# A change to a kernel

A Trainium2 kernel in Tile. Each change is traced through the code before it is run; then its result is given, and at the end why.

## The inputs

From the reference program:

~~~python
D_MODEL = 1024
BATCH = 1
SEQ = 256
DEPTH = 2
N_A_LAYERS = DEPTH // 2
N_B_LAYERS = DEPTH - N_A_LAYERS
PLE_DIM = 256
SSM_DIM = D_MODEL
SSM_GROUP_DIM = 16
SSM_GROUPS = SSM_DIM // SSM_GROUP_DIM
SSM_STATE = 64
SSM_CHUNK = 128
N_HEADS = 8
HEAD_DIM = 64
Q_BLOCK = 128
REL_BUCKETS = 32
REL_MAX_EXACT = REL_BUCKETS // 2
REL_MAX_DIST = 128
D_FF = 2816
CONV_WIDTH = 3
NEG_INF = -1e30
EPS = 1e-6
A_HEADS = 8
A_KV_HEADS = 2
A_WIDTH = A_HEADS * HEAD_DIM
A_KV_WIDTH = A_KV_HEADS * HEAD_DIM
IDX_HEADS = 4
IDX_DIM = 64
IDX_SCALE = (IDX_HEADS * IDX_DIM) ** -0.5
TOPK_MAX = 256
POOL_WINDOWS = (2, 4, 8, 16)
POOL_GROUP = 128
POOL_WIDTH = POOL_GROUP * len(POOL_WINDOWS)
EVEN_MIX_WIDTH = A_WIDTH + POOL_WIDTH
EVEN_IN_COLS = A_WIDTH + 2 * A_KV_WIDTH + IDX_HEADS * IDX_DIM + IDX_DIM + IDX_HEADS + POOL_WIDTH
C_HEADS = 16
C_WIDTH = C_HEADS * HEAD_DIM
D_FF_2 = -(-8 * D_MODEL // (3 * 256)) * 256
N_EVEN = (DEPTH + 1) // 2
N_ODD = DEPTH // 2
def setup_inputs(seed=0):
    out = dict(first_inputs(seed))
    for name, value in second_inputs(seed + 1).items():
        if name != "x":
            out[name + "_2"] = value
    return out
def setup_inputs(seed=0):
    import zlib
    import numpy as np
    out = dict(_drawn_inputs(seed))
    spreads = {}
    factors = {'ssm_norm': 3.835,
     'ssm_lambda_re': 8.0,
     'lambda_q1': 3.418,
     'lambda_k1': 4.62,
     'lambda_q2': 2.94,
     'lambda_k2': 4.326,
     'ple_norm': 3.691,
     'ev_q_norm_g_2': 8.0,
     'ev_k_norm_g_2': 8.0}
    for name, (base, spread) in spreads.items():
        noise = np.random.default_rng([zlib.crc32(name.encode()), seed]).standard_normal(out[name].shape)
        drawn = base * np.exp(spread * noise) if base else spread * noise
        out[name] = __import__('jax').numpy.asarray(drawn.astype(out[name].dtype))
    for name, factor in factors.items():
        out[name] = (out[name] * factor).astype(out[name].dtype)
    return out
~~~

## The kernel

This version passes the check below. Parts that the changes do not touch are left out, as marked.

~~~python
import heapq
import math
import numpy as np
import concourse.bass as bass
import concourse.tile as tile
from concourse import mybir
F32 = mybir.dt.float32
F32R = mybir.dt.float32r
I32 = mybir.dt.int32
AF = mybir.ActivationFunctionType
ALU = mybir.AluOpType
AX = mybir.AxisListType
PSUM = bass.MemoryType.PSUM
DRAM = bass.MemoryType.DRAM
P = 128
E = mybir.EngineType
T = 256
KD = 8
NFF = 22
EPS = 1e-6
NEG = -1e30
GONE = -3.0e38
LAM_INIT = 0.8 - 0.6 * math.exp(-0.3)
WEIGHTS = []
def tiles_fm(w, order=None):
    k, n = w.shape
    t = w.reshape(k // P, P, n // P, P).transpose(2, 0, 1, 3)
    if order is not None:
        t = t[order]
    return t.reshape(-1, P, P)
def tiles_tm(w, wide):
    k, n = w.shape
    t = w.reshape(k // P, P, n // (P * wide), wide, P).transpose(2, 0, 3, 1, 4)
    return t.reshape(-1, P, P)
def pack(tl):
    n = tl.shape[0]
    return np.ascontiguousarray(tl.reshape(n // 16, 16, P, P).transpose(0, 2, 1, 3).reshape(n // 16, P, 2048))
def pair_order(n):
    return [i + o for i in range(n) for o in (0, n)]
KVQ = ([("k", 0), ("q", 0), ("v", 0)] + [(a, h) for h in (1, 2) for a in "kq"] + [("v", 1)]
       + [(a, h) for h in range(3, 8) for a in "kq"])
def kvq(k, v, q):
    src = {"k": tiles_fm(k).reshape(8, 8, P, P), "q": tiles_fm(q).reshape(8, 8, P, P),
           "v": tiles_tm(v, 4).reshape(2, 32, P, P)}
    return np.concatenate([src[a][i] for a, i in KVQ])
def w_arrays(d):
    out = {}
    out["w_in"] = tiles_fm(d["ssm_w_in"][0])
    out["w_glu"] = tiles_fm(d["ssm_w_glu"][0], pair_order(8))
    for i in range(2):
        out[f"w_up{i}"] = tiles_fm(d["ffn_w_up"][i], pair_order(NFF))
        out[f"w_down{i}"] = tiles_fm(d["ffn_w_down"][i])
        out[f"w_proj{i}"] = tiles_fm(d["ple_w_proj"][i])
        out[f"w_gate{i}"] = tiles_fm(d["ple_w_gate"][i])
    out["w_kvq"] = kvq(d["kv_w"][:, :1024], d["kv_w"][:, 1024:], d["attn_w_q"][0])
    out["w_o"] = tiles_fm(d["attn_w_o"][0])
    e = d["ev_w_in_2"][0]
    q, k, v, qi, ki, wi, u = np.split(e, [512, 640, 768, 1024, 1088, 1092], axis=1)
    z = np.zeros((1024, 124), e.dtype)
    q = q.reshape(1024, 2, 4, 64).transpose(0, 2, 1, 3).reshape(1024, 512)
    out["w_ev"] = np.concatenate([
        tiles_fm(qi), tiles_fm(np.concatenate([ki, ki], axis=1)),
        tiles_tm(np.concatenate([v, wi, z], axis=1), 2), tiles_fm(k), tiles_fm(q), tiles_fm(u, [3, 2, 1, 0])])
    o = d["ev_w_out_2"][0]
    oa = o[:512].reshape(2, 4, 64, 1024).transpose(1, 0, 2, 3).reshape(512, 1024)
    out["w_evo"] = tiles_fm(np.concatenate([oa, o[512:]], axis=0))
    s = d["od_w_qkv_2"][0]
    out["w_okvq"] = kvq(s[:, 1024:2048], s[:, 2048:], s[:, :1024])
    out["w_odo"] = tiles_fm(d["od_w_out_2"][0])
    for i in range(2):
        out[f"w_13{i}"] = tiles_fm(np.concatenate([d["ffn_w1_2"][i], d["ffn_w3_2"][i]], axis=1), pair_order(NFF))
        out[f"w_2{i}"] = tiles_fm(d["ffn_w2_2"][i])
    return {n: pack(t) for n, t in out.items()}
W_ORDER = ["w_glu", "w_up0", "w_down0", "w_proj0", "w_gate0", "w_kvq", "w_o",
           "w_up1", "w_down1", "w_proj1", "w_gate1", "w_ev", "w_evo", "w_130", "w_20",
           "w_okvq", "w_odo", "w_131", "w_21"]
def fm(v):
    return v.reshape(-1, P).T
def two(v):
    return np.concatenate([v, v])[:, None]
def vec_columns(d):
    cols = {}
# ... lines 83 to 101 left out
VEC_W = {"ssm_norm": 8, "ssm_d": 8, "kv_norm": 8, "attn_norm": 8}
# ... lines 103 to 107 left out
def offsets(widths):
    o, r = {}, 0
    for n, w in widths.items():
        o[n] = (r, w)
        r += w
    return o, r
VEC_O, VEC_N = offsets(VEC_W)
PRM_W = {"lr": 98, "li": 98, "ldt": 98, "lq": 128, "lk": 128}
PRM_O, PRM_N = offsets(PRM_W)
def ssm_params(d):
    def both(a):
        st = np.concatenate([a.T, a.T], axis=0)
        pr = a.reshape(32, 2, 64).transpose(1, 2, 0).reshape(P, 32)
        return np.concatenate([st, pr, np.zeros((P, 2), a.dtype)], axis=1)
# ... lines 122 to 132 left out
BUCKET_FROM = list(range(16)) + [16, 19, 21, 24, 27, 31, 35, 40, 46, 52, 59, 67, 77, 87, 99, 113]
CST_W = {"ident": 128, "ones": 128, "tri": 128, "gmask": 2, "blk2": 2, "sgn": 1, "iota": 32}
CST_O, CST_N = offsets(CST_W)
def constants():
    c = np.zeros((P, CST_N), np.float32)
    def put(n, a):
        o, w = CST_O[n]
        c[:, o:o + w] = a
# ... lines 141 to 169 left out
class Weights:
    def __init__(self, nc, aps):
        self.nc = nc
        self.blocks = []
        self.start = {}
        for n in W_ORDER:
            self.start[n] = 16 * len(self.blocks)
            self.blocks += [aps[n][j] for j in range(aps[n].shape[0])]
        self.raw, self.split = {}, {}
        self.next_raw, self.next_split = 0, 0
        self.limit = len(self.blocks)
    def pools(self, raw_pool, part_pool, raw_bufs, part_bufs):
        self.raw_pool, self.part_pool = raw_pool, part_pool
        self.raw_bufs, self.part_bufs = raw_bufs, part_bufs
    def fetch(self, src):
        raw = self.raw_pool.tile([P, 16, P], F32, tag="raw", name="wraw")
        self.nc.sync.dma_start(out=raw.rearrange("p a b -> p (a b)"), in_=src)
        return raw
    def divide(self):
# ... lines 189 to 193 left out
        hi = self.part_pool.tile([P, 8, P], F32R, tag="hi", name="whi")
        lo = self.part_pool.tile([P, 8, P], F32R, tag="lo", name="wlo")
# ... lines 196 to 201 left out
    def advance(self, h):
        while self.next_split <= min(h + self.part_bufs - 1, 2 * self.limit - 1):
            self.divide()
    def get(self, n, i, wide=1):
        t = self.start[n] + i
        h = t // 8
        while self.next_split <= h:
            self.divide()
        hi, lo = self.split[h]
        j = t % 8
        if wide == 1:
            return hi[:, j], lo[:, j]
        return (hi[:, j:j + wide].rearrange("p a b -> p (a b)"),
                lo[:, j:j + wide].rearrange("p a b -> p (a b)"))
    def done(self, n, i):
        h = (self.start[n] + i) // 8
        for old in [o for o in self.split if o < h]:
            del self.split[old]
        self.advance(h)
class Slots:
    def __init__(self, places):
        self.places, self.n = places, 0
    def tile(self, shape, dtype, tag, name):
        p, t = self.places[self.n % len(self.places)]
        self.n += 1
        return p.tile(shape, dtype, tag=t, name=name)
SLACK = dict(norm=2.0, k=2.0, head=2.0, choose=2.0, pair=2.0, win=2.0, stick=2.0)
class Flow:
    def __init__(self):
        self.t, self.q, self.n = 0.0, [], 0
    def go(self, gen, slack=2.0):
        try:
            d = next(gen)
        except StopIteration:
            return
        self.n += 1
        heapq.heappush(self.q, (self.t + slack * d, self.n, gen, slack))
    def pe(self, us):
        self.t += us
        while self.q and self.q[0][0] <= self.t:
            self.go(*heapq.heappop(self.q)[2:])
    def flush(self):
        while self.q:
            due, _, gen, slack = heapq.heappop(self.q)
            self.t = max(self.t, due)
            self.go(gen, slack)
def build(nc, tc, A, out, stop=None):
    from contextlib import ExitStack
    top = ExitStack()
    V, S, G, PE = nc.vector, nc.scalar, nc.gpsimd, nc.tensor
    pool = lambda name, bufs, **k: tc.tile_pool(name=name, bufs=bufs, **k)
    keep = top.enter_context(pool("keep", 1))
    actp = top.enter_context(pool("act", 2))
    smallp = top.enter_context(pool("small", 2))
# ... lines 256 to 258 left out
    def bank(p, tag):
        return p.tile([P, 512], F32, tag=tag, name=tag)
    mmbank = lambda: bank(pmm, "mm")
    scbank = lambda: bank(psc, "sc")
    sbank = lambda: bank(psc, "sc")
    x = keep.tile([P, KD, T], F32, name="xres")
    vec = keep.tile([P, VEC_N], F32, name="vec")
    cst = keep.tile([P, CST_N], F32, name="cst")
    def vcol(n, i=0):
        o, _ = VEC_O[n]
        return vec[:, o + i:o + i + 1]
    def con(n):
        o, w = CST_O[n]
        return cst[:, o:o + w]
    ident, ones, tri = con("ident"), con("ones"), con("tri")
    mhalf = keep.tile([P, 1], F32, name="mhalf")
    G.memset(mhalf, -0.5)
    lam = keep.tile([P, 1], F32, name="lam")
    W = Weights(nc, A)
    flow = Flow()
    def tmp(p, name, w=T):
        return p.tile([P, w], F32, tag=name, name=name)
    def parts(name, k=KD):
        hi = actp.tile([P, k, T], F32R, tag="ahi", name=name + "hi")
        lo = actp.tile([P, k, T], F32R, tag="alo", name=name + "lo")
        return hi, lo
    def split_to(hi, lo, src):
        S.copy(hi, src)
        V.tensor_sub(lo, src, hi)
    def inv_root(st, n, count, name, r2=None):
        ms = smallp.tile([P, n], F32, tag=name + "m", name=name + "m")
        if r2 is None:
            V.tensor_scalar(ms, st[:, 0:n], 1.0 / count, EPS, op0=ALU.mult, op1=ALU.add)
        else:
            h = n // 2
            for t in range(2):
                V.tensor_scalar(ms[:, t * h:t * h + h], st[:, t * h:t * h + h], r2[:, t:t + 1], EPS,
                                op0=ALU.mult, op1=ALU.add)
        rr = smallp.tile([P, n], F32, tag=name + "r", name=name + "r")
        G.tensor_tensor(rr, ms, mhalf.to_broadcast([P, n]), op=ALU.pow)
        return rr
    class Norm:
        def __init__(self, gains, name, native=None):
            self.gains = gains
            self.native = native
            self.h = [] if native is not None else [parts(name + str(i)) for i in range(len(gains))]
            self.acc = smallp.tile([P, T], F32, tag="sqacc", name="sqacc")
        def feed(self, k):
            if self.native is not None:
                S.activation(self.native[:, k], x[:, k], AF.Copy, scale=vcol(self.gains[0], k))
            for g, (hi, lo) in zip(self.gains, self.h):
                S.activation(hi[:, k], x[:, k], AF.Copy, scale=vcol(g, k))
                V.scalar_tensor_tensor(lo[:, k], x[:, k], vcol(g, k), hi[:, k], op0=ALU.mult, op1=ALU.subtract)
            if k == 0:
                S.activation(self.acc, x[:, k], AF.Square)
            else:
                sq = smallp.tile([P, T], F32, tag="sq", name="sq")
                S.activation(sq, x[:, k], AF.Square)
                G.tensor_tensor(self.acc, self.acc, sq, op=ALU.add)
            if k == KD - 1 and self.native is None:
                flow.go(self.chain(), SLACK["norm"])
        def chain(self):
            yield 1.9
            self.stats()
            flow.t += 0.35
            yield 1.9
            self.spread()
            flow.t += 0.25
        def stats(self):
            ps = sbank()
            for t in range(2):
                PE.matmul(ps[:, t:t + 1], self.acc[:, t * P:t * P + P], ones[:, 0:1], start=True, stop=True,
                          skip_group_check=True)
            self.rc = inv_root(ps, 2, 1024, "n")
        def spread(self):
            ps = sbank()
            for t in range(2):
                PE.transpose(ps[:, T + t * P:T + t * P + P], self.rc[:, t:t + 1].to_broadcast([P, P]), ident)
            self.rb = smallp.tile([P, T], F32, tag="rb", name="rb")
            V.tensor_copy(self.rb, ps[:, T:2 * T])
    def rb_of(n):
        while not hasattr(n, "rb"):
            flow.pe(0.1)
        return n.rb
    KSTEP = 0.327
    def prod3(ps, wh, wl, hi, lo, first, last):
        PE.matmul(ps, wh, hi, start=first, stop=False, skip_group_check=True)
        PE.matmul(ps, wh, lo, start=False, stop=False, skip_group_check=True)
        PE.matmul(ps, wl, hi, start=False, stop=last, skip_group_check=True)
        flow.pe(KSTEP)
    def mm(name, tiles, kt, h, order=None, hs=None):
        banks = [mmbank() for _ in tiles]
        order = order or list(range(kt))
        for j, k in enumerate(order):
            for j2, (t0, ps) in enumerate(zip(tiles, banks)):
                if hs is not None:
                    h = hs[j2]
                wh, wl = W.get(name, t0 + k)
                prod3(ps[:, :T], wh, wl, h[0][:, k], h[1][:, k], j == 0, j == kt - 1)
        W.done(name, tiles[-1] + kt)
        return banks
    def mm_tm(name, tile0, kt, h, wide):
        banks = [mmbank(), mmbank()]
        for k in range(kt):
            wh, wl = W.get(name, tile0 + k * wide, wide)
            for t, ps in enumerate(banks):
                ps = ps[:, :wide * P]
                ah, al = [q[:, k, t * P:t * P + P] for q in h]
                PE.matmul(ps, ah, wh, start=k == 0, stop=False, skip_group_check=True)
                PE.matmul(ps, ah, wl, start=False, stop=False, skip_group_check=True)
                PE.matmul(ps, al, wh, start=False, stop=k == kt - 1, skip_group_check=True)
                flow.pe(KSTEP * wide / 2)
        W.done(name, tile0 + kt * wide)
        return banks
    def finish_out():
        for k in range(0, KD, 2):
            nc.sync.dma_start(out=out[:, k:k + 2], in_=x[:, k:k + 2])
        top.close()
    def residual(name, kt, h, nxt, order=None, ahead=None):
        groups = [(0, 1, 2), (3, 4), (5, 6), (7,)] if kt == KD else [(i,) for i in range(KD)]
        for g in groups:
            for i, ps in zip(g, mm(name, [i * kt for i in g], kt, h, order)):
                V.tensor_tensor(x[:, i], x[:, i], ps[:, :T], op=ALU.add)
                if nxt is not None:
                    nxt.feed(i)
    def ssm(nxt_gains):
        ctx = ExitStack()
        order = ExitStack()
        order.enter_context(tc.manual_schedule(engines={E.PE, E.DVE, E.Activation, E.Pool}))
        sp = ctx.enter_context(pool("ssm", 1))
        sl = ctx.enter_context(pool("slots", 1))
# ... lines 390 to 394 left out
        W.limit = W.start["w_up0"] // 16
        prm = sp.tile([P, PRM_N], F32, name="prm")
        SY = nc.sync
# ... lines 398 to 403 left out
        bst = sl.tile([P, 64, 16], F32, tag="m0", name="bst")
        bsw = sl.tile([P, 64, 16], F32, tag="m1", name="bsw")
        cc = sp.tile([P, 2, 64, 16], F32, tag="cx", name="cc")
# ... lines 407 to 410 left out
        hpi = sp.tile([P, 1], F32, name="hpi")
        G.memset(hpi, math.pi / 2)
        hx = actp.tile([P, KD, T], F32, tag="ahi", name="hx")
        w1b = actp.tile([P, 2, 1024], F32, tag="alo", name="w1b")
        kbt = actp.tile([P, 2, 1024], F32, tag="ahi", name="kbt")
        wt = actp.tile([P, 2, 1024], F32, tag="alo", name="wt")
        n0 = Norm(["ssm_norm"], "n0", native=hx)
        ups = {}
        def w_in(f):
            if f % 2 == 0 and f // 2 + 1 > len(win) - 1 and f < 6:
                win.append(W.fetch(A["w_in"][f // 2 + 1]))
            ps = ups[f] = mmbank()
            for k in range(KD):
                PE.matmul(ps[:, :T], win[f // 2][:, 8 * (f % 2) + k], hx[:, k], start=k == 0, stop=k == KD - 1)
                flow.pe(0.43)
        C = 98
        ca = sp.tile([P, 64, 16, 8], F32, name="ca")
        spare = ca.rearrange("p a b c -> p (a b c)")
        used = [0]
        def carve(w):
            used[0] += w
            return spare[:, used[0] - w:used[0]]
# ... lines 433 to 436 left out
        LESS = 3.1415925
        def ev_exp(dst, src):
            c, t, kf, q = [carve(C) for _ in range(4)]
            M = M0 + 127.0
# ... lines 441 to 450 left out
        def to_turn(r, k):
            yield V.tensor_scalar(k, r, 1 / (2 * math.pi), M0, op0=ALU.mult, op1=ALU.add)
            yield V.tensor_scalar(k, k, -M0, None, op0=ALU.add)
            for q in PI2:
                yield V.scalar_tensor_tensor(r, k, -q, r, op0=ALU.mult, op1=ALU.add)
        def angle():
            yield V.tensor_tensor(th, li, dt, op=ALU.mult)
            yield from to_turn(th, pt("kt"))
            yield V.tensor_scalar(ph, th[:, 64:96], 8.0, None, op0=ALU.mult)
            yield V.tensor_scalar(th, th, -LESS, LESS, op0=ALU.max, op1=ALU.min)
            S.activation(s1, th, AF.Sin)
            S.activation(c1, th, AF.Abs)
            S.activation(c1, c1, AF.Sin, scale=-1.0, bias=hpi)
            yield from to_turn(ph, phk)
            yield V.tensor_scalar(ph, ph, 1 / (2 * math.pi), None, op0=ALU.mult)
        lam2 = sp.tile([P, 2, 64], F32, name="lam2")
# ... lines 467 to 469 left out
        G.tensor_tensor(lam2, lq, lk, op=ALU.mult)
        G.tensor_tensor(den, l64, l64, op=ALU.mult)
        G.tensor_tensor(u1, i64, i64, op=ALU.mult)
        G.tensor_tensor(den, den, u1, op=ALU.add)
# ... lines 474 to 478 left out
        mag = sp.tile([P, C], F32, name="mag")
        ph = sp.tile([P, 32], F32, name="ph")
        phk = sp.tile([P, 32], F32, name="phk")
        m8 = sp.tile([P, 32], F32, name="m8c")
        for _ in ev_exp(dt, ldt):
            pass
        V.tensor_tensor(a1, lr, dt, op=ALU.mult)
# ... lines 486 to 490 left out
        pr = sp.tile([P, 9, 64], F32, name="powr")
        pi = sp.tile([P, 9, 64], F32, name="powi")
# ... lines 493 to 495 left out
        psg = sp.tile([P, 8, 64], F32, name="psg")
        prv = sp.tile([P, 8, 64], F32, name="prv")
        def powers(k):
            sh = [P, k, 64]
            br_ = lambda q: q[:, k:k + 1].to_broadcast(sh)
            t1, t2, t3, t4 = [pw4[:, q, :k] for q in range(4)]
            src_r, src_i = pr[:, 1:k + 1], pi[:, 1:k + 1]
            V.tensor_tensor(t1, src_r, br_(pr), op=ALU.mult)
            V.tensor_tensor(t2, src_i, br_(pi), op=ALU.mult)
            V.tensor_tensor(t3, src_r, br_(pi), op=ALU.mult)
            V.tensor_tensor(pr[:, k + 1:2 * k + 1], t1, t2, op=ALU.subtract)
            V.tensor_tensor(t4, src_i, br_(pr), op=ALU.mult)
            V.tensor_tensor(pi[:, k + 1:2 * k + 1], t3, t4, op=ALU.add)
        def turned(ks):
            for k in ks:
                S.activation(psg[:, 8 - k], pi[:, k], AF.Copy, scale=sgn)
                S.copy(prv[:, 8 - k], pr[:, k])
        pw4 = carve(1024).rearrange("p (q a b) -> p q a b", q=4, a=4)
        fbs = sl.tile([P, 64, 16], F32, tag="fbs", name="fbs")
        fbw = sp.tile([P, 64, 16], F32, tag="fbw", name="fbw")
# ... lines 516 to 523 left out
        V.tensor_tensor(fr, am, l64, op=ALU.mult)
        V.tensor_tensor(u2, am, i64, op=ALU.mult)
        V.tensor_tensor(u1, pi[:, 1], i64, op=ALU.mult)
        V.tensor_tensor(fi, fi, u2, op=ALU.subtract)
        V.tensor_tensor(fr, fr, u1, op=ALU.add)
        V.tensor_tensor(fi, fi, den, op=ALU.mult)
        V.tensor_tensor(fr, fr, den, op=ALU.mult)
        V.tensor_scalar(fi, fi, sgn, -1.0, op0=ALU.mult, op1=ALU.mult)
        G.tensor_tensor(fbw, bsw, bq(fr), op=ALU.mult)
        powers(1)
        turned((1, 2))
        V.tensor_tensor(fbs, bst, bq(fr), op=ALU.mult)
        powers(2)
        turned((3, 4))
        V.tensor_tensor(tm1, bsw, bq(fi), op=ALU.mult)
        n0.stats()
        G.tensor_tensor(tm2, bst, bq(fi), op=ALU.mult)
        powers(4)
        turned((5, 6, 7, 8))
        V.tensor_tensor(fbs, fbs, tm1, op=ALU.add)
        G.tensor_tensor(fbw, tm2, fbw, op=ALU.subtract)
        G.tensor_tensor(m8, mag[:, 64:96], mag[:, 64:96], op=ALU.mult)
        for _ in range(2):
            G.tensor_tensor(m8, m8, m8, op=ALU.mult)
        S.activation(c1t, c1t, AF.Copy, scale=sgn)
        def m1_of(f, eng):
            g8 = slice(8 * f, 8 * f + 8)
            if eng is V:
                m1 = sl.tile([P, 8, 16, 8], F32, tag=f"m{on_dve.index(f) % 2}", name="m1")
            else:
                m1 = kbt[:, on_pool.index(f)].rearrange("p (g c k) -> p g c k", g=8, c=16)
            m2 = sl.tile([P, 8, 16, 8], F32, tag="m2" if eng is V else "m3", name="m2")
# ... lines 556 to 562 left out
        def ca_of(f, eng):
            g = slice(8 * f, 8 * f + 8)
            sh = [P, 8, 16, 7]
            t2 = sl.tile([P, 8, 16, 7], F32, tag="m2" if eng is V else "m3", name="cat")
            pk = lambda q: q[:, 1:8, g].rearrange("p k g -> p g k").unsqueeze(2).to_broadcast(sh)
            ck = lambda q: q[:, g].unsqueeze(3).to_broadcast(sh)
            S.copy(ca[:, g, :, 0], c1t[:, g])
            eng.tensor_tensor(t2, ck(c2t), pk(pi), op=ALU.mult)
            eng.tensor_tensor(ca[:, g, :, 1:8], ck(c1t), pk(pr), op=ALU.mult)
            eng.tensor_tensor(ca[:, g, :, 1:8], ca[:, g, :, 1:8], t2, op=ALU.subtract)
        w1s = [w1b[:, 0], w1b[:, 1], wt[:, 0], wt[:, 1]]
        def w1_of(f, m1):
            w1 = w1s[f % 4].rearrange("p (a b) -> p a b", a=8)
            for hf in range(2):
                tp = scbank()
                for q in range(4):
                    PE.transpose(tp[:, q * P:q * P + P], m1[:, 4 * hf + q].rearrange("p c k -> p (c k)"), ident)
                S.copy(w1[:, 4 * hf:4 * hf + 4].rearrange("p a b -> p (a b)"), tp)
            return w1
        u = sp.tile([P, KD, 8, 32], F32, name="u")
        ud = dram.tile([KD, 8, 16, 8, 32], F32, name="ud")
        yd = dram.tile([KD, 8, 16, 8, 32], F32, name="yd")
# ... lines 585 to 587 left out
        def u_of(f):
            rb = n0.rb
            V.tensor_tensor(u[:, f].rearrange("p s j -> p j s"), ups.pop(f)[:, :T].rearrange("p (j s) -> p j s", s=8),
                            rb.rearrange("p (j s) -> p j s", s=8), op=ALU.mult)
            if f % 2:
                SY.dma_start(out=ud[f - 1:f + 1].rearrange("f g c s j -> (g c) f (s j)"),
                             in_=u[:, f - 1:f + 1].rearrange("p f s j -> p f (s j)"))
                ug = ut.tile([P, 16, 32], F32, tag="ug", name="ug")
                SY.dma_start(out=ug, in_=ud[f - 1:f + 1].rearrange("f g c s j -> (c s) (f g) j"))
                ugs[f - 1], ugs[f] = ug[:, 0:8], ug[:, 8:16]
        def turn_state(f):
            w1[f] = w1_of(f, m1.pop(f))
        def state_in(f):
            m1[f] = m1_of(f, G if f in on_pool else V)
        Q = 16
        er = sl.tile([P, 32, 32], F32, tag="er", name="er")
        ei = sl.tile([P, 32, 32], F32, tag="ei", name="ei")
        md = sl.tile([P, 32, 32], F32, tag="md", name="md")
        xst = []
        fl = lambda q: q.rearrange("p a b -> p (a b)")
        def turns():
            kk = sl.tile([P, 32, 32], F32, tag="m2", name="turnk")
            io = con("iota").unsqueeze(1).to_broadcast([P, 32, 32])
            V.tensor_tensor(ei, ph.unsqueeze(2).to_broadcast([P, 32, 32]), io, op=ALU.mult)
            V.tensor_scalar(kk, ei, M0, None, op0=ALU.add)
            V.scalar_tensor_tensor(ei, kk, -M0, ei, op0=ALU.add, op1=ALU.subtract)
            S.activation(er, ei, AF.Abs)
            S.activation(er, er, AF.Sin, scale=-2 * LESS, bias=hpi)
            S.activation(ei, ei, AF.Sin, scale=-2 * LESS)
            S.copy(md, m8.unsqueeze(2).to_broadcast([P, 32, 32]))
            G.memset(md[:, :, 0:1], 0.0)
        def scan(hf, sre, sim):
            q = slice(Q * hf, Q * hf + Q)
            sr, si = [b.rearrange("p (a b) -> p a b", a=Q) for b in (sre, sim)]
            xst.append(sp.tile([P, 32, 32], F32, tag="fbw" if hf == 0 else "xsb", name="xst"))
            G.memset(xst[-1][:, :, 0:1], 0.0)
            a, b, c, d = [sl.tile([P, Q, 32], F32, tag="z" + n, name="z" + n) for n in "abcd"]
            V.tensor_tensor(a, sr, er[:, q], op=ALU.mult)
            V.tensor_tensor(b, si, ei[:, q], op=ALU.mult)
            V.tensor_tensor(c, si, er[:, q], op=ALU.mult)
            V.tensor_tensor(d, sr, ei[:, q], op=ALU.mult)
            V.tensor_tensor(a, a, b, op=ALU.add)
# ... lines 630 to 635 left out
            V.tensor_tensor(b, b, ei[:, q], op=ALU.mult)
            xv = xst[hf].rearrange("p (q e) j -> p q e j", e=2)
            for e in range(2):
                r = slice(64 * e, 64 * e + 64)
# ... lines 640 to 643 left out
        def sums(f):
            if f % 4 == 0:
                acc[f // 4] = (sbank(), sbank()) if f == 0 else (mmbank(), mmbank())
            for q in range(4):
                for e in range(2):
                    for ri, dst in enumerate(acc[f // 4]):
                        a = (f % 4) * P + q * 32
                        PE.matmul(dst[64 * e:64 * e + 64, a:a + 32], w1[f][:, 2 * q + e, 64 * ri:64 * ri + 64],
                                  ugs[f][:, 2 * q + e], start=True, stop=True, skip_group_check=True)
        acc = {}
        gm = con("gmask")
# ... lines 655 to 671 left out
        def within(f, kb):
            ps = ins[f] = mmbank()
            for k in range(8):
                PE.matmul(ps[:, 32 * k:T], kb[:, k].rearrange("p g c -> p (g c)"),
                          u[:, f, 0:8 - k].rearrange("p s j -> p (s j)"), start=k == 0, stop=k == 7,
                          skip_group_check=True)
        def own(f):
            uf = u[:, f].rearrange("p s j -> p (s j)")
            V.scalar_tensor_tensor(uf, uf, vcol("ssm_d", f), ins.pop(f)[:, :T], op0=ALU.mult, op1=ALU.add)
        ins = {}
        ybs = {}
        def across(f):
# ... lines 684 to 690 left out
            yw = sl.tile([P, 16, 32], F32, tag="z" + "abcd"[f // 2], name="yw")
            S.copy(yw.rearrange("p a b -> p (a b)"), ps)
            SY.dma_start(out=yd[f:f + 2].rearrange("f g c s j -> (c s) (f g) j"), in_=yw)
            if f % 4 == 0:
                ybs["t"] = sl.tile([P, 4, 8, 32], F32, tag=f"m{f // 4}", name="yb")
# ... lines 696 to 700 left out
        def finish(fs):
            last = None
            for f in fs:
                gg = ut.tile([P, T], F32, tag="gg", name="gg")
                V.tensor_tensor(gg, u[:, f].rearrange("p s j -> p (s j)"), ybs[f].rearrange("p s j -> p (s j)"), op=ALU.add)
                S.activation(gg, gg, AF.Gelu_apprx_tanh)
                S.copy(gh[:, f], gg)
                if last is not None:
                    V.tensor_sub(gl[:, last[0]], last[1], gh[:, last[0]])
                last = f, gg
            V.tensor_sub(gl[:, last[0]], last[1], gh[:, last[0]])
# ... lines 712 to 791 left out
        W.part_bufs = 6
# ... lines 793 to 795 left out
        def glu(i, pv, pg):
            sg = ut.tile([P, T], F32, tag="gg", name="sg")
            S.activation(sg, pg[:, :T], AF.Sigmoid)
            V.tensor_tensor(sg, sg, pv[:, :T], op=ALU.mult)
            xs = x[:, i].rearrange("p (j s) -> p j s", s=8)
            V.tensor_tensor(xs, xs, sg.rearrange("p (s j) -> p j s", s=8), op=ALU.add)
            n1.feed(i)
# ... lines 803 to 809 left out
    def first(groups):
        return groups
    def ffn_up(name, n, prod, pair):
        for i in range(NFF):
            t0 = 2 * i * KD
            if i == 0:
                pg, pv = mm(name, [t0, t0 + KD], KD, n.h[0])
            else:
                pg, = mm(name, [t0], KD, n.h[0])
                pv, = mm(name, [t0 + KD], KD, n.h[0])
            pair(i, pg, pv, rb_of(n), prod[0][:, i], prod[1][:, i])
    def conv_ffn(l, n, nxt):
        with pool("ffn", 1) as fp, pool("fft", 3) as tp:
            prod = [fp.tile([P, NFF, T], F32R, name=f"prod{q}") for q in range(2)]
            def conv(ps, col, rb):
                uu = tmp(tp, "uu")
                V.tensor_tensor(uu, ps[:, :T], rb, op=ALU.mult)
                c = tmp(tp, "cv")
                S.activation(c, uu, AF.Identity, scale=vcol(f"cw{l}2", col), bias=vcol(f"cb{l}", col))
                V.scalar_tensor_tensor(c[:, 1:], uu[:, :T - 1], vcol(f"cw{l}1", col), c[:, 1:], op0=ALU.mult, op1=ALU.add)
                w0 = tmp(tp, "cw")
                S.activation(w0[:, 2:], uu[:, :T - 2], AF.Copy, scale=vcol(f"cw{l}0", col))
                G.tensor_tensor(c[:, 2:], c[:, 2:], w0[:, 2:], op=ALU.add)
                return c
            def pair(i, pg, pv, rb, ph, pl):
                g = conv(pg, i, rb)
                v = conv(pv, NFF + i, rb)
                S.activation(g, g, AF.Gelu_apprx_tanh)
                V.tensor_tensor(g, g, v, op=ALU.mult)
                split_to(ph, pl, g)
            ffn_up(f"w_up{l}", n, prod, pair)
            residual(f"w_down{l}", NFF, prod, nxt())
    def swiglu(l, n, nxt):
        with pool("swi", 1) as fp, pool("swt", 3) as tp:
            prod = [fp.tile([P, NFF, T], F32R, name=f"prod{q}") for q in range(2)]
            def pair(i, pg, pv, rb, ph, pl):
                g = tmp(tp, "uu")
                V.tensor_tensor(g, pg[:, :T], rb, op=ALU.mult)
                S.activation(g, g, AF.Silu)
                v = tmp(tp, "cv")
                V.tensor_tensor(v, pv[:, :T], rb, op=ALU.mult)
                G.tensor_tensor(g, g, v, op=ALU.mult)
                split_to(ph, pl, g)
            ffn_up(f"w_13{l}", n, prod, pair)
            residual(f"w_2{l}", NFF, prod, nxt())
    def ple_ready(pp, l):
        pin = pp.tile([P, 2, T], F32, name="pin")
        S.dma_start(out=pin, in_=A["p"][:, l])
        ph = pp.tile([P, 2, T], F32R, name="pph")
        pl = pp.tile([P, 2, T], F32R, name="ppl")
        split_to(ph, pl, pin)
        return ph, pl, pp.tile([P, KD, T], F32, name="pj")
    def ple(l, n, nxt, tp, ph, pl, pj):
        for i in range(KD):
            ps, = mm(f"w_proj{l}", [i * 2], 2, (ph, pl))
            S.copy(pj[:, i], ps[:, :T])
        nx = nxt()
# ... lines 867 to 875 left out
    def head_norm(tp, ps, n, gain, dst, mark):
# ... lines 877 to 883 left out
        if not hasattr(n, "r64"):
            n.r64 = smallp.tile([P, 2], F32, tag="r64", name="r64")
# ... lines 886 to 905 left out
    done = set()
    def wait_for(*marks):
        while not all(m in done for m in marks):
            yield 0.3
    taken = {}
    def grab(what, most):
        while taken.get(what, 0) >= most:
            yield 0.3
        taken[what] = taken.get(what, 0) + 1
    def leave(what):
        taken[what] -= 1
    def softmax(tp, banks, bias0, bias1):
        sc = tp.tile([P, 2, 384], F32, tag="sc", name="sc")
        mx = smallp.tile([P, 4], F32, tag="mx", name="mx")
# ... lines 920 to 923 left out
        nm = smallp.tile([P, 4], F32, tag="nm", name="nm")
        V.tensor_scalar(nm, mx, -1.0, None, op0=ALU.mult)
        sm = smallp.tile([P, 4], F32, tag="sm", name="sm")
# ... lines 927 to 930 left out
        rs = smallp.tile([P, 4], F32, tag="rs4", name="rs4")
        V.reciprocal(rs, sm)
        return sc, rs
    def score_pair(qt, kt):
        banks = (scbank(), scbank())
        for c in range(2):
            r = slice(64 * c, 64 * c + 64)
            PE.matmul(banks[c][:, 0:P], qt[r, 0:P], kt[r, 0:P], start=True, stop=True, skip_group_check=True)
            PE.matmul(banks[c][:, P:384], qt[r, P:T], kt[r, 0:T], start=True, stop=True, skip_group_check=True)
        flow.t += 1.3
        return banks
    def turn(tp, w):
        ps = scbank()
        for j in range(3):
            PE.transpose(ps[:, j * P:j * P + P], w[:, j * P:j * P + P], ident)
        flow.t += 0.35
        wt = tmp(tp, "wt", 384)
        S.copy(wt, ps[:, 0:384])
        return wt
    def rel_bias(ap):
        bias = ap.tile([P, 8, T], F32, name="bias")
        with pool("relb", 1) as rp:
            hot = rp.tile([64, 384], F32, name="hot")
            rl = rp.tile([64, 8], F32, name="rl")
# ... lines 955 to 960 left out
            lut = rp.tile([8, 384], F32, name="lut")
            V.tensor_copy(lut, st[0:8, 0:384])
            bd = dram.tile([8, P, 384], F32, name="bd")
# ... lines 964 to 967 left out
    def diff_attn(ap, bias, n, nxt):
        with pool("dft", 3) as tp:
            kn = ap.tile([P, KD, T], F32, name="kn")
            qn = ap.tile([P, KD, T], F32, name="qn")
            vt = ap.tile([P, 2, 1024], F32, name="vt")
            gq = ap.tile([P, 1], F32, name="gq")
            V.tensor_scalar(gq, vcol("q_norm"), 0.125, None, op0=ALU.mult)
            gs = ap.tile([P, 1], F32, name="gs")
            V.tensor_scalar(gs, vcol("subln"), 1.0 - LAM_INIT, None, op0=ALU.mult)
            oh, ol = [ap.tile([P, KD, T], F32R, name=q) for q in ("ohi", "olo")]
            def head(h, ps):
# ... lines 979 to 1008 left out
                for t in range(2):
                    PE.transpose(st[:, T + t * P:T + t * P + P], rr[:, t:t + 1].to_broadcast([P, P]), ident)
                flow.t += 0.25
                V.scalar_tensor_tensor(po_s, po_s, gs, st[:, T:2 * T], op0=ALU.mult, op1=ALU.mult)
                split_to(oh[:, h], ol[:, h], po_s)
                done.add(("o", h))
            t = 0
            for step in KVQ:
                if step[0] == "v":
                    e = step[1]
                    for tt, ps in enumerate(mm_tm("w_kvq", t, KD, n.h[0], 4)):
                        rb_of(n)
                        S.activation(vt[:, tt, e * 512:e * 512 + 512], ps, AF.Copy, scale=n.rc[:, tt:tt + 1])
                    done.add(("v", e))
                    t += 32
                    continue
                h = step[1]
                if step == ("k", 0):
                    pk, pq = mm("w_kvq", [t, t + KD], KD, None, hs=(n.h[0], n.h[1]))
                    flow.go(head_norm(tp, pk, n, vcol("k_norm"), kn[:, h], ("k", h)), SLACK["k"])
                    flow.go(head(h, pq), SLACK["head"])
                    t += 2 * KD
                    continue
                if step == ("q", 0):
                    continue
                ps, = mm("w_kvq", [t], KD, n.h[0 if step[0] == "k" else 1])
                t += KD
                if step[0] == "k":
                    flow.go(head_norm(tp, ps, n, vcol("k_norm"), kn[:, h], ("k", h)), SLACK["k"])
                else:
                    flow.go(head(h, ps), SLACK["head"])
            nx = nxt()
            tail("o", "w_o", (oh, ol), nx)
            return nx
    def tail(mark, name, h, nxt, order=None):
        order = order or list(range(KD))
        g = (0, 1, 2)
        banks = [mmbank() for _ in g]
        for j, k in enumerate(order):
            while (mark, k) not in done:
                flow.pe(0.1)
            for i, ps in zip(g, banks):
                wh, wl = W.get(name, i * KD + k)
                prod3(ps[:, :T], wh, wl, h[0][:, k], h[1][:, k], j == 0, j == KD - 1)
        W.done(name, 3 * KD)
        for i, ps in zip(g, banks):
            V.tensor_tensor(x[:, i], x[:, i], ps[:, :T], op=ALU.add)
            nxt.feed(i)
        for i in range(3, KD):
            ps, = mm(name, [i * KD], KD, h, order=order)
            V.tensor_tensor(x[:, i], x[:, i], ps[:, :T], op=ALU.add)
            nxt.feed(i)
    def even(n, nxt):
        with pool("ev", 1) as ep, pool("evt", 3) as tp:
            cnt = ep.tile([P, 4, T], F32, name="cnt")
            S.dma_start(out=cnt, in_=A["cnt"])
            pw = ep.tile([P, 4, P], F32, name="pw")
            S.dma_start(out=pw, in_=A["poolw"])
            qi = ep.tile([P, 2, T], F32, name="qi")
            ki = ep.tile([P, T], F32, name="ki")
            ps = mm("w_ev", [0, KD, 2 * KD], KD, n.h[0])
            for i in range(2):
                V.tensor_tensor(qi[:, i], ps[i][:, :T], rb_of(n), op=ALU.mult)
            V.tensor_tensor(ki, ps[2][:, :T], n.rb, op=ALU.mult)
            vt = ep.tile([P, 2, 132], F32, name="vte")
            wi = ep.tile([P, 2, 4], F32, name="wi")
            for t, ps in enumerate(mm_tm("w_ev", 24, KD, n.h[0], 2)):
                S.activation(vt[:, t], ps[:, 0:132], AF.Copy, scale=n.rc[:, t:t + 1])
            V.tensor_scalar(wi, vt[:, :, 128:132], 1.0 / 16, None, op0=ALU.mult)
            oh, ol = parts("oe")
            sel = ep.tile([P, 384], F32, name="sel")
            score = ep.tile([P, 384], F32, name="score")
            def choose():
                yield 0.5
                for t, (a, z) in ((1, (P, 384)), (0, (0, P))):
                    for h in range(4):
                        r = slice(64 * (h % 2), 64 * (h % 2) + 64)
                        bk = scbank()
                        PE.matmul(bk[:, 0:z - a], qi[r, h // 2, t * P:t * P + P], ki[r, 0:z - a], start=True, stop=True)
                        flow.t += 0.43 if t else 0.22
                        rl = tmp(tp, "rl")
                        S.activation(rl[:, 0:z - a], bk[:, 0:z - a], AF.Relu)
                        if h == 0:
                            V.tensor_scalar(score[:, a:z], rl[:, 0:z - a], wi[:, t, h:h + 1], None, op0=ALU.mult)
                        else:
                            V.scalar_tensor_tensor(score[:, a:z], rl[:, 0:z - a], wi[:, t, h:h + 1], score[:, a:z],
                                                   op0=ALU.mult, op1=ALU.add)
# ... lines 1096 to 1098 left out
                    for r in range(8):
                        m8 = smallp.tile([P, 8], F32, tag="m8", name="m8")
# ... lines 1101 to 1108 left out
            kn = ep.tile([P, T], F32, name="kne")
            gq = ep.tile([P, 1], F32, name="gqe")
            V.tensor_scalar(gq, vcol("ev_q"), 0.125, None, op0=ALU.mult)
            qn = ep.tile([P, 4, T], F32, name="qne")
            def windows(g, ps):
                uu = tmp(tp, "pu")
                V.tensor_tensor(uu, ps[:, :T], n.rb, op=ALU.mult)
                cur = uu
                for lv in range(g + 1):
                    d = 1 << lv
                    nx = tmp(tp, "ps")
                    G.tensor_tensor(nx[:, d:], cur[:, d:], cur[:, :T - d], op=ALU.add)
                    S.copy(nx[:, :d], cur[:, :d])
                    cur = nx
                G.tensor_tensor(cur, cur, cnt[:, g], op=ALU.mult)
                G.tensor_tensor(cur, cur, uu, op=ALU.subtract)
                yield 3.0 + g
                ps = scbank()
                PE.matmul(ps[:, :T], pw[:, g], cur, start=True, stop=True)
                flow.t += 0.45
                y = tmp(tp, "py")
                S.activation(y, ps[:, :T], AF.Copy, scale=vcol("pscale", g))
                split_to(oh[:, 4 + g], ol[:, 4 + g], y)
                done.add(("eo", 4 + g))
            def pair(i, ps):
# ... lines 1134 to 1137 left out
                for c in range(2):
                    for j, (a, z) in enumerate(((0, P), (P, 384))):
                        V.tensor_scalar(sc[:, c, a:z], sc[:, c, a:z], rs[:, 2 * j + c:2 * j + c + 1], None, op0=ALU.mult)
                yield 5.0
# ... lines 1142 to 1148 left out
                po = scbank()
                for c, wt in enumerate(wts):
                    r = slice(64 * c, 64 * c + 64)
                    PE.matmul(po[r, 0:T], vt[:, 0, r], wt[:, 0:T], start=True, stop=False, skip_group_check=True)
                    PE.matmul(po[r, P:T], vt[:, 1, r], wt[:, T:384], start=False, stop=True, skip_group_check=True)
                flow.t += 1.3
                leave("wt")
                split_to(oh[:, i], ol[:, i], po[:, :T])
                done.add(("eo", i))
            ps, = mm("w_ev", [40], KD, n.h[0])
            flow.go(head_norm(tp, ps, n, vcol("ev_k"), kn, "ek"), SLACK["k"])
            for i in range(4):
                ps, = mm("w_ev", [48 + i * KD], KD, n.h[0])
                flow.go(pair(i, ps), SLACK["pair"])
            for g in (3, 2, 1, 0):
                ps, = mm("w_ev", [80 + (3 - g) * KD], KD, n.h[0])
                flow.go(windows(g, ps), SLACK["win"])
            nx = nxt()
            tail("eo", "w_evo", (oh, ol), nx, order=[7, 6, 5, 4, 0, 1, 2, 3])
            return nx
    def odd(n, nxt):
        with pool("od", 1) as ep, pool("odt", 3) as tp, pool("lsp", 4) as lsp:
            kn = ep.tile([P, KD, T], F32, name="kno")
            qn = ep.tile([P, KD, T], F32, name="qno")
            vt = ep.tile([P, 2, 1024], F32, name="vto")
            oh, ol = parts("oo")
            S.preload_act_table_set("natural_log_exp_and_others")
            def stick(i, ps):
# ... lines 1177 to 1180 left out
                for c in range(2):
                    r = slice(64 * c, 64 * c + 64)
                    PE.matmul(z[c][:, 0:T], kn[r, i, 0:P], qn[r, i, 0:T], start=True, stop=True, skip_group_check=True)
                    PE.matmul(z[c][:, T:384], kn[r, i, P:T], qn[r, i, P:T], start=True, stop=True, skip_group_check=True)
                flow.t += 1.3
                blocks = lambda q: q.rearrange("p (b t) -> p b t", b=3)[:, 0:3:2]
                pat = dict(pattern=[[0, 2], [1, P]], base=0, channel_multiplier=-1, compare_op=ALU.is_gt, fill=0.0)
                sps, lss = [], []
                for c in range(2):
# ... lines 1190 to 1194 left out
                    sp_ = lsp.tile([P, 384], F32, tag="spl", name="spl")
                    V.scalar_tensor_tensor(sp_, zz, 0.0, l, op0=ALU.max, op1=ALU.add)
                    ls = lsp.tile([P, 384], F32, tag="ls", name="ls")
                    V.scalar_tensor_tensor(ls, zz, 0.0, l, op0=ALU.min, op1=ALU.subtract)
                    G.affine_select(blocks(sp_), blocks(sp_), **pat)
                    sps.append(sp_)
# ... lines 1201 to 1257 left out
    W.limit = len(W.blocks)
    if stop in STOPS:
        W.limit = W.start[STOPS[stop]] // 16
# ... lines 1261 to 1295 left out
STOPS = {"ffn0": "w_proj0", "ple0": "w_kvq", "attn": "w_up1", "ple1": "w_ev", "even": "w_130", "sw0": "w_okvq", "odd": "w_131"}
def make(nc, tc, ins, out, stop=None):
    build(nc, tc, ins, out, stop)
_STOP = None
def kernel(**inputs):
# ... lines 1301 to 1306 left out
    for n, a in device_arrays(d).items():
        arrays[f"in_{n}"] = a
        aps[n] = nc.dram_tensor(f"in_{n}", a.shape, mybir.dt.from_np(a.dtype), kind="ExternalInput").ap()
    out = nc.dram_tensor("out_0_dram", (P, KD, T), F32, kind="ExternalOutput").ap()
# ... lines 1311 to 1316 left out
~~~

## The check

Each version is built for the chip and then run in the instruction-level simulator with its race detector on. The run must end, and the outputs must be finite and agree with the reference within bounds. A version can fail by a data race, a semaphore race, a deadlock, NaN or inf, wrong values, a read of memory that it has not written, or a refusal by the build. The simulator fills memory that was never written with NaN and refuses most reads of bytes that still belong to an earlier tile. Tile gives a tile its slot at its first write; tiles of one tag take their slots in the order in which the code first writes them, while other ready work may be reordered; a deadlock over slots is found when the kernel is built.

## Change 1, to the kernel above

~~~diff
--- before.py
+++ after.py
@@ -35,6 +35,12 @@
 def pack(tl):
     n = tl.shape[0]
     return np.ascontiguousarray(tl.reshape(n // 16, 16, P, P).transpose(0, 2, 1, 3).reshape(n // 16, P, 2048))
+TAIL = 6
+LAST = 2
+EV_ORDER = [7, 6, 5, 4, 0, 1, 2, 3]
+def tiles_tail(w, order=range(8)):
+    t = tiles_fm(w).reshape(8, 8, P, P)[:, list(order)]
+    return np.concatenate([t[:TAIL].swapaxes(0, 1).reshape(-1, P, P), t[TAIL:].reshape(-1, P, P)])
 def pair_order(n):
     return [i + o for i in range(n) for o in (0, n)]
 KVQ = ([("k", 0), ("q", 0), ("v", 0)] + [(a, h) for h in (1, 2) for a in "kq"] + [("v", 1)]
@@ -53,7 +59,7 @@
         out[f"w_proj{i}"] = tiles_fm(d["ple_w_proj"][i])
         out[f"w_gate{i}"] = tiles_fm(d["ple_w_gate"][i])
     out["w_kvq"] = kvq(d["kv_w"][:, :1024], d["kv_w"][:, 1024:], d["attn_w_q"][0])
-    out["w_o"] = tiles_fm(d["attn_w_o"][0])
+    out["w_o"] = tiles_tail(d["attn_w_o"][0])
     e = d["ev_w_in_2"][0]
     q, k, v, qi, ki, wi, u = np.split(e, [512, 640, 768, 1024, 1088, 1092], axis=1)
     z = np.zeros((1024, 124), e.dtype)
@@ -63,10 +69,10 @@
         tiles_tm(np.concatenate([v, wi, z], axis=1), 2), tiles_fm(k), tiles_fm(q), tiles_fm(u, [3, 2, 1, 0])])
     o = d["ev_w_out_2"][0]
     oa = o[:512].reshape(2, 4, 64, 1024).transpose(1, 0, 2, 3).reshape(512, 1024)
-    out["w_evo"] = tiles_fm(np.concatenate([oa, o[512:]], axis=0))
+    out["w_evo"] = tiles_tail(np.concatenate([oa, o[512:]], axis=0), EV_ORDER)
     s = d["od_w_qkv_2"][0]
     out["w_okvq"] = kvq(s[:, 1024:2048], s[:, 2048:], s[:, :1024])
-    out["w_odo"] = tiles_fm(d["od_w_out_2"][0])
+    out["w_odo"] = tiles_tail(d["od_w_out_2"][0])
     for i in range(2):
         out[f"w_13{i}"] = tiles_fm(np.concatenate([d["ffn_w1_2"][i], d["ffn_w3_2"][i]], axis=1), pair_order(NFF))
         out[f"w_2{i}"] = tiles_fm(d["ffn_w2_2"][i])
@@ -273,6 +279,8 @@
     ident, ones, tri = con("ident"), con("ones"), con("tri")
     mhalf = keep.tile([P, 1], F32, name="mhalf")
     G.memset(mhalf, -0.5)
+    zero = keep.tile([P, P], F32R, name="zero")
+    G.memset(zero, 0.0)
     lam = keep.tile([P, 1], F32, name="lam")
     W = Weights(nc, A)
     flow = Flow()
@@ -346,14 +354,14 @@
         PE.matmul(ps, wh, lo, start=False, stop=False, skip_group_check=True)
         PE.matmul(ps, wl, hi, start=False, stop=last, skip_group_check=True)
         flow.pe(KSTEP)
-    def mm(name, tiles, kt, h, order=None, hs=None):
+    def mm(name, tiles, kt, h, order=None, hs=None, stored=False):
         banks = [mmbank() for _ in tiles]
         order = order or list(range(kt))
         for j, k in enumerate(order):
             for j2, (t0, ps) in enumerate(zip(tiles, banks)):
                 if hs is not None:
                     h = hs[j2]
-                wh, wl = W.get(name, t0 + k)
+                wh, wl = W.get(name, t0 + (j if stored else k))
                 prod3(ps[:, :T], wh, wl, h[0][:, k], h[1][:, k], j == 0, j == kt - 1)
         W.done(name, tiles[-1] + kt)
         return banks
@@ -1042,20 +1050,37 @@
             return nx
     def tail(mark, name, h, nxt, order=None):
         order = order or list(range(KD))
-        g = (0, 1, 2)
-        banks = [mmbank() for _ in g]
-        for j, k in enumerate(order):
-            while (mark, k) not in done:
+        banks = [mmbank() for _ in range((TAIL + 1) // 2)]
+        for ps in banks:
+            PE.matmul(ps.rearrange("p (a b) -> p a b", a=4), zero, zero.unsqueeze(1).to_broadcast([P, 4, P]), start=True, stop=False, skip_group_check=True)
+        half = [banks[i // 2][:, T * (i % 2):T * (i % 2) + T] for i in range(TAIL)]
+        many = KD - LAST
+        def step(j, i, ps):
+            k = order[j]
+            wh, wl = W.get(name, j * TAIL + i)
+            PE.matmul(ps, wh, h[0][:, k], start=False, stop=False, skip_group_check=True)
+            PE.matmul(ps, wh, h[1][:, k], start=False, stop=False, skip_group_check=True)
+            PE.matmul(ps, wl, h[0][:, k], start=False, stop=j == KD - 1, skip_group_check=True)
+            flow.pe(KSTEP)
+        def wait(j):
+            while (mark, order[j]) not in done:
                 flow.pe(0.1)
-            for i, ps in zip(g, banks):
-                wh, wl = W.get(name, i * KD + k)
-                prod3(ps[:, :T], wh, wl, h[0][:, k], h[1][:, k], j == 0, j == KD - 1)
-        W.done(name, 3 * KD)
-        for i, ps in zip(g, banks):
-            V.tensor_tensor(x[:, i], x[:, i], ps[:, :T], op=ALU.add)
-            nxt.feed(i)
-        for i in range(3, KD):
-            ps, = mm(name, [i * KD], KD, h, order=order)
+        for j in range(many):
+            wait(j)
+            for i, ps in enumerate(half):
+                step(j, i, ps)
+        for j in range(many, KD):
+            wait(j)
+        for i0 in range(0, TAIL, 2):
+            for i in range(i0, min(i0 + 2, TAIL)):
+                for j in range(many, KD):
+                    step(j, i, half[i])
+            for i in range(i0, min(i0 + 2, TAIL)):
+                V.tensor_tensor(x[:, i], x[:, i], half[i], op=ALU.add)
+                nxt.feed(i)
+        W.done(name, TAIL * KD)
+        for i in range(TAIL, KD):
+            ps, = mm(name, [i * KD], KD, h, order=order, stored=True)
             V.tensor_tensor(x[:, i], x[:, i], ps[:, :T], op=ALU.add)
             nxt.feed(i)
     def even(n, nxt):
@@ -1164,7 +1189,7 @@
                 ps, = mm("w_ev", [80 + (3 - g) * KD], KD, n.h[0])
                 flow.go(windows(g, ps), SLACK["win"])
             nx = nxt()
-            tail("eo", "w_evo", (oh, ol), nx, order=[7, 6, 5, 4, 0, 1, 2, 3])
+            tail("eo", "w_evo", (oh, ol), nx, order=EV_ORDER)
             return nx
     def odd(n, nxt):
         with pool("od", 1) as ep, pool("odt", 3) as tp, pool("lsp", 4) as lsp:
~~~

### Trace

1. The diff, hunk by hunk.
- Constants `TAIL = 6`, `LAST = 2`, `EV_ORDER`, and the host function `tiles_tail`, which reorders 64 weight tiles.
- `w_o`, `w_evo`, `w_odo` are packed through `tiles_tail`; shapes stay 4 blocks of 16 tiles.
- New tile `zero` in pool `keep`, `[P, P]` F32R, 512 bytes per partition, written by `G.memset(zero, 0.0)`.
- `mm` gains `stored`, which picks weight index `t0 + j`.
- `tail` is rewritten: three banks of tag "mm", one zeroing matmul per bank, six half-bank accumulators, new weight indices, tags "hi" and "lo" read in a new order.
- `even` passes `EV_ORDER`.

2. Do host layout and device index agree? `tiles_fm(w).reshape(8, 8, P, P)` is `[i][k]`, and `[:, list(order)]` makes it `[i][j]` with k = order[j]. `t[:6].swapaxes(0, 1)` stores tile (i, j) at `j*6 + i`, indices 0 to 47. `t[6:]` stores it at `48 + (i-6)*8 + j = i*8 + j`.
`step` reads `W.get(name, j * TAIL + i)` against `h[0][:, order[j]]`. For `w_evo`, j=0, i=0 gives index 0 with k=7. j=4, i=3 gives index 27 with k=0. j=7, i=5 gives index 47 with k=3.
`mm(..., stored=True)` reads `i*8 + j` against `h[..][:, k]`: 48 to 55 for i=6, 56 to 63 for i=7. The indices match for both orders. The `tail` call in `odd` is left out.

3. Are the zeroing matmul's operands legal? The stationary operand `zero` is `[128, 128]` F32R. The moving operand `zero.unsqueeze(1).to_broadcast([P, 4, P])` has pattern partition, step 0 × 4, step 1 × 128, so N = 512. The output `ps.rearrange("p (a b) -> p a b", a=4)` is 512 contiguous fp32 columns, one 2 KiB bank, which is the limit in the Trainium skill, "PSUM — Partial Sum Buffer".
Partitions come from dim 0 only, and the step-0 dim stays inside the row. Both operands share one dtype and lie in SBUF. Whether a step-0 F32R moving operand is accepted, the Trainium skill does not say.

4. Who writes `zero` first? `G.memset(zero, 0.0)` covers all 128 × 128 elements before any read, and Tile orders the GpSimd write ahead of the PE read. Its neighbour on GpSimd, `G.memset(mhalf, -0.5)`, touches another tile.
The printed writers of F32R tiles are `S.copy`, `S.activation`, `V.tensor_sub` and `V.scalar_tensor_tensor`; a GpSimd memset into F32R is new. The element is 4 bytes in SBUF, which GpSimd can reach. On an F32R memset the Trainium skill does not say, so this stays an open risk of refusal.

5. Can two groups share a bank? The same PSUM page warns that a second `first_mm` in a bank clears the first group's written-bits. Here each bank gets exactly one `start=True`, the zero product over all 128 partitions and 512 columns. It clears the bits, overwrites with 0.0 and sets the bits everywhere.
Every matmul in `step` has `start=False` and adds onto that. `half[0]` is bank 0 columns 0–255, `half[1]` bank 0 columns 256–511, `half[5]` bank 2 columns 256–511: disjoint columns. Each half receives 8 × 3 = 24 products: j = 0..5 in the first loop, j = 6, 7 in the last.
`stop=True` on `half[0]` while `half[1]` is open changes no bits, as that page states for `last_mm`. The page also states that matmuls start and complete in program order, so the zero product lands first. Stale NaN in the bank is overwritten, not added to. The sums are complete.

6. Is there a bank conflict at evacuation? For i0=0 the code issues `step(6,0)`, `step(7,0)`, `step(6,1)`, `step(7,1)`, and only then `V.tensor_tensor(x[:, 0], x[:, 0], half[0])` and the same for `half[1]`. No PE write into bank 0 follows those reads. For i0=2 the PE writes bank 1 while VectorE reads bank 0; for i0=4, bank 2.
Reads and writes of one bank belong to one tile, and Tile orders different engines on it. Each add has one PSUM input. `nxt.feed(i)` reads `x`, not PSUM. No collision arises.

7. Weight slots in the first loop. Each matrix has whole blocks of 16 tiles, so `start[n]` is a multiple of 16 and halves hold 8 tiles. Relative halves: j=0 reads 0–5 (half 0), j=1 reads 6–11 (halves 0, 1), j=3 reads 18–23 (half 2), j=5 reads 30–35 (halves 3, 4). The order only rises.
`get` calls `divide` while `next_split <= h`; a new half needs the slot of an older half whose matmuls were all issued earlier. No `done` runs inside, so `self.split` keeps halves 0–5 and no lookup misses.

8. Weight slots in the last loop. i=0 reads 36 (half 4) and 42 (half 5); i=1 reads 37, 43; i=3 reads 39, 45; i=4 reads 40, 46; i=5 reads 41, 47. Halves 4 and 5 alternate, so two slots per tag must be live together. `W.part_bufs = 6` is printed, and the old `tail` held three halves at once.
`W.done(name, 48)` gives h = 6, and the splits it makes reuse slots of halves up to 5, all read by then. `mm` then reads halves 6 and 7. The pool's size and the body of `divide` are left out. No slot cycle shows.

9. Slots of tag "mm". `tail` still takes three banks, but the zero products are their first writes and are issued before `wait(0)`. The PE therefore needs all three slots while heads are pending. Are earlier "mm" banks freed by work that needs later PE instructions?
In the old code the three first writes came after `(mark, order[0])` was done, which for `diff_attn` is head 0. That head finishes early, so the old first writes probably stood at nearly the same point, with heads 6 and 7 pending. For `even`, `windows(g, ps)` reads its bank in `V.tensor_tensor(uu, ps[:, :T], n.rb)` before the first `yield`, inside `flow.go`. Those banks are released without later PE work.
The lines where `head`, `pair`, `stick` and `head_norm` read their banks, and the size of `pmm`, are left out. The printed PE work of pending heads uses "sc" banks.

10. Readiness and space. `wait(j)` precedes each read of `h[..][:, order[j]]`; both j = 6 and j = 7 are awaited before the last loop. The removed loop's waits on `(mark, k)` all reappear. `feed` is still called for i = 0..7 in rising order, so `k == 0` initialises `acc` and `k == KD - 1` starts the chain. SBUF grows by 512 bytes per partition; the total cannot be formed from the printed pools.

11. Weighing. No certain fault follows from the printed lines. Possible ones, in order of meeting: a refusal of the F32R memset or the broadcast moving operand, a shortage of 512 bytes, and a slot deadlock on "mm" from the earlier first writes. The riskiest new access is two accumulations in one bank with no `start` of their own. It is closed by the single full-bank `start=True` zero matmul, and the reads are kept clear by finishing both halves before `V.tensor_tensor`. The version is expected to pass.

Verdict before the run: it passes the check (chance of passing: 62 in 100).

### Result

The version was refused by the build.

~~~text
AssertionError: memset: ap has dtype dt.float32r, which MEMSET cannot write (the compiler back end fails NEFF generation with NCC_IXCG864, an ISA check); memset a float32 bitcast of the access pattern instead, ap.bitcast(dt.float32), which fills it with the constant's float32 bits (a float32r matmul truncates the low 12 mantissa bits of whatever the tile holds)
  line 1337, in kernel: build(nc, tc, aps, out, _STOP)
  line 283, in build: G.memset(zero, 0.0)
~~~

## Trying a fix

Step 4 left open whether GpSimd may memset an F32R tile. The message, raised at line 283, `G.memset(zero, 0.0)`, settles it: MEMSET cannot write dt.float32r, NCC_IXCG864. The repair must write the same zero bits through a float32 bitcast, leaving `zero` F32R for the PE.

~~~diff
--- before.py
+++ after.py
@@ -281,5 +281,5 @@
     G.memset(mhalf, -0.5)
     zero = keep.tile([P, P], F32R, name="zero")
-    G.memset(zero, 0.0)
+    G.memset(zero.bitcast(F32), 0.0)
     lam = keep.tile([P, 1], F32, name="lam")
     W = Weights(nc, A)
~~~

The memset now sees a float32 pattern over the same 128 × 128 elements, and zero has the same bits in both types, so truncation changes nothing. The tile stays F32R for both matmul operands. What the first fault may hide: a refusal of those operands because their writer was float32, a refusal of the step-0 moving pattern, 512 bytes too few, or a deadlock on the "mm" slots. The message itself names this form, which weighs for a pass. Chance of passing: 77 in 100.

The patched version passed the check.

The pass confirms that a memset through the float32 bitcast is accepted and that the rest of the change, the zeroing products with their step-0 moving operand, the three early "mm" banks and the half-bank sums, builds and agrees with the reference in the simulator; the patched version was not run on a chip. The patch cures the fault, adds no order and gives up no part of the change. The printed lines show no other memset into an F32R tile.

## Why change 1 failed

The deciding rule comes from the message: the dtype of the access pattern handed to MEMSET decides, and float32r is refused. It ties the rule to the instruction and the dtype, not to GpSimd or to the size of an element. Before the change the printed memsets, on `mhalf`, `hpi`, `md` and `xst`, all had F32 targets, and the printed F32R tiles were written by other instructions. The build stopped before it traced any layer, so the new `tail` was not reached in that run.

On a chip. The build refuses this version, so no program exists and nothing reaches a chip.

The trace in hindsight. Step 4 reached the line and called it "an open risk of refusal", but also reasoned from size and memory: "The element is 4 bytes in SBUF, which GpSimd can reach". That shows reach, not that MEMSET accepts the dtype.

Step 11 listed the refusal first among the possible faults, in order of meeting only. It then named the shared-bank accumulation as the riskiest access and ended "The version is expected to pass", assuming without a check that the open risk would fall the legal way.

The printed code gave a warning: the new line paired an instruction and a dtype without precedent, at a point that the build meets before any layer. It deserved more weight in the forecast.

With the fill mended, the patched version passed. The other suspicions of step 11, a refused broadcast operand, a shortage of 512 bytes and a deadlock on the "mm" slots, did not come true under the check. The weight order of steps 2, 7 and 8 and the shared-bank sums of step 5 are borne out by outputs that agree with the reference, though no run tested any of them alone.

To carry over. When a change adds a `memset`, check the dtype of the access pattern given to it, whatever the tile is for: the build refuses float32r there, and a fill through a float32 bitcast of the same tile is accepted. An open legality question on such a new line outranks risks further down that the trace has already closed.
